# A change to a kernel

A Trainium2 kernel in Tile for eight cores. Each change is traced through the code before it is run; then its result is given, and at the end why.

## The inputs

From the reference program:

~~~python
D_MODEL = 1024
BATCH = 1
SEQ = 2048
DEPTH = 1
D_MIX = D_MODEL
D_RWKV = D_MIX // 2
D_CONV = D_MIX - D_RWKV
HEAD_SIZE = 64
N_RWKV_HEADS = D_RWKV // HEAD_SIZE
CONV_GROUPS = 8
CONV_WIDTH = 3
D_DECAY_LORA = 64
D_AAA_LORA = 64
D_GATE_LORA = 160
D_FF = -(-(8 * D_MODEL) // (3 * 256)) * 256
D_SHIFTED = 3 * D_RWKV + D_DECAY_LORA + D_AAA_LORA + D_GATE_LORA
D_IN = D_SHIFTED + 3 * D_CONV
LOG_DECAY_SCALE = 0.606531
RMS_EPS = 1e-6
GN_EPS = 64e-5
NORM_EPS = 1e-12
kernel_name = "hybrid_rwkv7_shortconv_encoder_block"
_drawn_inputs = setup_float32
def setup_float32(seed: int = 0) -> dict:
    key = jax.random.key(0)
    ks = jax.random.split(key, 32)
    def nrm(k, shape, scale):
        return jax.random.normal(k, shape, jnp.float32) * scale
    L = DEPTH
    return {
        "x": nrm(ks[0], (BATCH, SEQ, D_MODEL), 1.0),
        "norm1_w": 1.0 + nrm(ks[1], (L, D_MODEL), 0.02),
        "w_in": nrm(ks[2], (L, D_MODEL, D_IN), D_MODEL ** -0.5),
        "mu_shift": jax.random.uniform(ks[3], (L, D_SHIFTED), jnp.float32),
        "w_up_f": nrm(ks[4], (L, D_DECAY_LORA, D_RWKV), D_DECAY_LORA ** -0.5),
        "w0_f": nrm(ks[5], (L, D_RWKV), 1.0),
        "w_up_b": nrm(ks[6], (L, D_DECAY_LORA, D_RWKV), D_DECAY_LORA ** -0.5),
        "w0_b": nrm(ks[7], (L, D_RWKV), 1.0),
        "a_up_f": nrm(ks[8], (L, D_AAA_LORA, D_RWKV), D_AAA_LORA ** -0.5),
        "a0_f": nrm(ks[9], (L, D_RWKV), 0.5),
        "a_up_b": nrm(ks[10], (L, D_AAA_LORA, D_RWKV), D_AAA_LORA ** -0.5),
        "a0_b": nrm(ks[11], (L, D_RWKV), 0.5),
        "g_up": nrm(ks[12], (L, D_GATE_LORA, D_RWKV), D_GATE_LORA ** -0.5),
        "k_k": 0.85 + nrm(ks[13], (L, D_RWKV), 0.05),
        "k_a_f": 1.0 + nrm(ks[14], (L, D_RWKV), 0.05),
        "k_a_b": 1.0 + nrm(ks[15], (L, D_RWKV), 0.05),
        "r_k_f": nrm(ks[16], (L, N_RWKV_HEADS, HEAD_SIZE), 0.1),
        "r_k_b": nrm(ks[17], (L, N_RWKV_HEADS, HEAD_SIZE), 0.1),
        "gn_w": 1.0 + nrm(ks[18], (L, D_RWKV), 0.02),
        "gn_b": nrm(ks[19], (L, D_RWKV), 0.02),
        "conv_w": nrm(ks[20], (L, CONV_WIDTH, D_CONV), CONV_WIDTH ** -0.5),
        "w_out": nrm(ks[21], (L, D_MIX, D_MODEL), D_MIX ** -0.5),
        "norm2_w": 1.0 + nrm(ks[22], (L, D_MODEL), 0.02),
        "w_gate": nrm(ks[23], (L, D_MODEL, D_FF), D_MODEL ** -0.5),
        "w_up": nrm(ks[24], (L, D_MODEL, D_FF), D_MODEL ** -0.5),
        "w_down": nrm(ks[25], (L, D_FF, D_MODEL), D_FF ** -0.5),
        "norm_f_w": 1.0 + nrm(ks[26], (D_MODEL,), 0.02),
    }
def setup_float32(seed=0):
    import zlib
    import numpy as np
    out = dict(_drawn_inputs(seed))
    spreads = {}
    factors = {'k_k': 8.0,
     'k_a_f': 4.787,
     'k_a_b': 4.63,
     'gn_w': 8.0,
     'gn_b': 8.0,
     'norm2_w': 4.629,
     'norm_f_w': 2.801}
    for name, (base, spread) in spreads.items():
        noise = np.random.default_rng([zlib.crc32(name.encode()), seed]).standard_normal(out[name].shape)
        drawn = base * np.exp(spread * noise) if base else spread * noise
        out[name] = __import__('jax').numpy.asarray(drawn.astype(out[name].dtype))
    for name, factor in factors.items():
        out[name] = (out[name] * factor).astype(out[name].dtype)
    return out
def setup_inputs():
    return {k: jnp.asarray(v).astype(jnp.bfloat16) for k, v in setup_float32(0).items()}
~~~

## The kernel

This version passes the check below. Parts that the changes do not touch are left out, as marked.

~~~python
from concourse import mybir
from concourse.libnrt import PhysicalAddress, get_dma_mask_from_physical, logical_to_physical_core_id
import concourse.bass as bass
import concourse.tile as tile
BF = mybir.dt.bfloat16
F32 = mybir.dt.float32
AF = mybir.ActivationFunctionType
ALU = mybir.AluOpType
HC = 0.606531 / 2
GROUPS = [list(range(8))]
NS, NM, NQ = 25, 8, 14
def input_shard_spec():
    return {}
def kernel(tc, ins, outs):
    nc = tc.nc
    V, S, G, T = nc.vector, nc.scalar, nc.gpsimd, nc.tensor
    out_d = outs[0]
    ins = {k: v[tuple(slice(None) for _ in v.shape)] for k, v in ins.items()}
    def d2(name):
        ap = ins[name]
        return ap[0] if len(ap.shape) == 3 else ap
    persist = tc.alloc_tile_pool(name="persist", bufs=1)
    consts = persist
    left = "left"
    psum = tc.alloc_tile_pool(name="psum", bufs=1, space=bass.MemoryType.PSUM)
    def psj(name, shape=(128, 512), dt=F32):
        return psum.tile(list(shape), dt, name=name, tag="pj", bufs=2)
    def psy(name, shape=(128, 512), dt=F32):
        return psum.tile(list(shape), dt, name=name, tag="py", bufs=2)
    def psw(name, shape=(128, 512), dt=F32):
        return psum.tile(list(shape), dt, name=name, tag="pw", bufs=4)
    win_pool = tc.alloc_tile_pool(name="winp", bufs=1, side="right")
    wkv = tc.alloc_tile_pool(name="wkv", bufs=1)
    def P(name, shape, dt=BF):
        return persist.tile(list(shape), dt, name=name)
    def W(name, shape, dt=BF):
        n = 1
        for q in shape[1:]:
            n *= q
        n *= 2 if dt == BF else 4
        if n == 1024:
            return wkv.tile(list(shape), dt, name=name, tag='q', bufs=NQ)
        if n == 2048:
            return wkv.tile(list(shape), dt, name=name, tag="s", bufs=NS)
        if n == 4096:
            return wkv.tile(list(shape), dt, name=name, tag="m", bufs=NM)
        return wkv.tile(list(shape), dt, name=name)
    def WT(name, tag, bufs, shape, dt=BF):
        return wkv.tile(list(shape), dt, name=name, tag=tag, bufs=bufs)
# ... lines 50 to 65 left out
    cols = {}
    nrow = [0, 0]
    def prow_load(eng, g, key, n, src, width=128):
        cols[key] = 64 * g + nrow[g]
        eng.dma_start(prow[g][nrow[g]:nrow[g] + n, 0:width], src)
        nrow[g] += n
    def vec(name):
        ap = ins[name]
        if name.startswith("r_k"):
            return ap[0].rearrange("h k -> (h k)")
        return ap[0] if len(ap.shape) == 2 else ap
# ... lines 77 to 84 left out
    wkv_ = win_pool.tile([128, 2, 8, 516], BF, name="win_kv", tag="kv", bufs=1)
    def load_win(key, a, b):
        if key in "kv":
            t = wkv_[:, "kv".index(key), :, 0:512]
        else:
            t = win_pool.tile([128, 8, b - a], BF, name="win_" + key, tag="w" + key, bufs=1)
        nc.sync.dma_start(t[:], w_in[:, :, a:b])
        win[key] = t
    load_win("lora", 1536, 1824)
    load_win("k", 512, 1024)
    for nm in ("k_a_f", "k_a_b", "a0_f", "a0_b"):
        prow_load(nc.sync, 1, nm, 4, rows(nm))
    for nm in ("r_k_f", "r_k_b", "gn_w", "gn_b"):
        prow_load(nc.sync, 1, nm, 4, rows(nm))
    prow_load(nc.sync, 1, "conv", 12, d2("conv_w").rearrange("w (r c) -> (w r) c", c=128))
    prow_load(nc.sync, 1, "norm2_w", 8, rows("norm2_w"))
# ... lines 101 to 103 left out
    aup = W("aup", [128, 2, 512])
    nc.sync.dma_start(aup[64:128, 0, :], d2("a_up_f"))
    nc.sync.dma_start(aup[64:128, 1, :], d2("a_up_b"))
    w0r = W("w0r", [1, 2, 512])
    nc.sync.dma_start(w0r[:, 0, :], ins["w0_f"])
    nc.sync.dma_start(w0r[:, 1, :], ins["w0_b"])
    load_win("r", 0, 512)
    load_win("v", 1024, 1536)
    gup = W("gup", [128, 2, 512])
    nc.sync.dma_start(gup[:, 0, :], d2("g_up")[0:128, :])
    nc.sync.dma_start(gup[0:32, 1, :], d2("g_up")[128:160, :])
    load_win("gc", 2336, 2848)
    load_win("hh", 2848, 3360)
    load_win("gb", 1824, 2336)
    def asel(out, in_, pattern, base, cm, op, fill=0.0):
        G.affine_select(out=out, in_=in_, pattern=pattern, base=base, channel_multiplier=cm,
                        compare_op=op, fill=fill)
    ident = P("ident", [128, 128])
# ... lines 122 to 132 left out
    V.memset(tiny[:], 1e-30)
    def rms_rstd(out, ss, tmp, n):
        G.tensor_scalar(tmp, ss, 1.0 / 1024, 1e-6, ALU.mult, ALU.add)
        G.tensor_tensor(out, tmp, mhalf[0:tmp.shape[0], 0:n], ALU.pow)
# ... lines 137 to 139 left out
    arsd = W("arsd", [128, 1], F32)
# ... lines 141 to 147 left out
    rs1 = W("rs1", [128, 4], F32)
    S.activation(rs1[:, 0:2], ss[:, 0:2], AF.Abs_reciprocal_sqrt, bias=epsr[:], scale=1.0 / 1024)
    V.scalar_tensor_tensor(junk_v[0:2], xh[:], 1.0, xh[:], ALU.mult, ALU.mult, accum_out=ss[0:2, 2:3])
    S.activation(rs1[0:2, 2:3], ss[0:2, 2:3], AF.Abs_reciprocal_sqrt, bias=epsr[0:2], scale=1.0 / 1024)
    xn = W("xn", [128, 2, 1024])
    V.tensor_scalar(xn[:, 0, :], x_sb[:, 0, :], rs1[:, 0:1], None, ALU.mult)
    S.activation(xn[:, 1, :], x_sb[:, 1, :], AF.Copy, scale=rs1[:, 1:2])
    xhn = W("xhn", [2, 1024])
    xn_i = V.tensor_scalar(xhn[:], xh[:], rs1[0:2, 2:3], mask[:], ALU.mult, ALU.mult)
    cv = P("cv", [128, 128], F32)
    def cv_load(g):
        pcv = psj("pcv", [128, 64], BF)
        T.transpose(pcv[:], prow[g][:], ident[0:64, 0:64])
        V.tensor_copy(cv[:, 64 * g:64 * g + 64], pcv[:])
    def col(key, i=0):
        c = cols[key] + i
        return cv[:, c:c + 1]
    ia = tc.issue_after(xn_i.ins)
# ... lines 166 to 168 left out
    ia = tc.issue_after(xn_i.ins)
    ia.__enter__()
    nmu = W("nmu", [128, 15], F32)
    hmu = W("hmu", [128, 15], F32)
    c0 = cols["mu"]
# ... lines 174 to 177 left out
    for kt in range(8):
# ... lines 179 to 186 left out
    for kt in range(8):
        T.transpose(pth[:, kt, :], xhn[:, kt * 128:(kt + 1) * 128], ident[0:2, 0:2])
    c0 = cols["norm1_w"]
    V.tensor_tensor(hT[:, :, 0:258:257], pth[:], cv[:, c0:c0 + 8].unsqueeze(2).to_broadcast([128, 8, 2]), ALU.mult)
    bd = {1: ident}
    def blockones(b):
        t = W(f"bd{b}", [128, 128]) if b < 64 else P("bd64", [128, 128])
        asel(t[:], ones[:], [[-b, 128 // b], [0, b]], 0, 1, ALU.is_ge)
        asel(t[:], t[:], [[b, 128 // b], [0, b]], b - 1, -1, ALU.is_ge)
        bd[b] = t
    blockones(64)
    tri = {}
    for key, cmul, stp, base in (("Ui", -1, 1, 0), ("Di", 1, -1, 0), ("Us", -1, 1, -1), ("Ds", 1, -1, -1)):
# ... lines 200 to 202 left out
    ia = tc.issue_after(xn_i.ins)
    ia.__enter__()
    cmat = W("cmat", [128, 128])
    V.scalar_tensor_tensor(cmat[:], bd[64][:], -1.0 / 64, ident[:], ALU.mult, ALU.add)
    j64 = P("j64", [128, 128])
    V.tensor_scalar(j64[:], bd[64][:], 1.0 / 64, None, ALU.mult)
    orow = W("orow", [1, 128])
    G.memset(orow[:], 1.0)
    ia.__exit__(None, None, None)
    def proj(key, i, n=128):
        ps = psj("pj")
        for kt in range(8):
            T.matmul(ps[0:n, 0:258], lhsT=win[key][:, kt, i * 128:i * 128 + n], rhs=hT[:, kt, :],
                     start=(kt == 0), stop=(kt == 7))
        return ps
    pmt = [W(f"pmt{i}", [128, 256], F32) for i in range(3)]
    pmi = [0]
    def shifted(key, i, mi, out, n=128):
        ps = proj(key, i, n)
        pm = pmt[pmi[0] % 3]
        pmi[0] += 1
        S.activation(pm[0:n, :], ps[0:n, 1:257], AF.Copy, scale=nmu[0:n, mi:mi + 1])
        V.scalar_tensor_tensor(pm[0:n, :], ps[0:n, 0:256], hmu[0:n, mi:mi + 1], pm[0:n, :], ALU.mult, ALU.add)
        V.scalar_tensor_tensor(out, ps[0:n, 2:258], hmu[0:n, mi:mi + 1], pm[0:n, :], ALU.mult, ALU.add)
    def shifted4(key, mi, out):
        sd = WT("sd_" + key, "sd", 1, [128, 4, 258])
        for i in range(4):
            ps = proj(key, i)
            S.activation(out[:, i, :], ps[:, 1:257], AF.Copy, scale=nmu[:, mi + i:mi + i + 1])
            S.activation(sd[:, i, :], ps[:, 0:258], AF.Copy, scale=hmu[:, mi + i:mi + i + 1])
        V.tensor_tensor(out[:], out[:], sd[:, :, 0:256], ALU.add)
        V.tensor_tensor(out[:], out[:], sd[:, :, 2:258], ALU.add)
    kT = W("kT", [128, 4, 256])
    rT = WT("rT", "rT", 1, [128, 4, 256])
    vT = WT("vT", "vT", 1, [128, 4, 256])
    kkr = W("kkr", [128, 4, 256])
# ... lines 239 to 241 left out
    lx = W("lx", [128, 256])
    shifted("lora", 0, 12, lx[:])
    txw = W("txw", [64, 256])
    S.activation(txw[:], lx[0:64, :], AF.Tanh)
    cv_load(1)
    hka = W("hka", [128, 8], F32)
    oka = W("oka", [128, 8], F32)
    c0 = cols["k_a_f"]
    V.tensor_scalar(hka[:], cv[:, c0:c0 + 8], 0.5, None, ALU.mult)
    V.tensor_scalar(oka[:], cv[:, c0:c0 + 8], -0.5, 1.0, ALU.mult, ALU.add)
    ha0 = W("ha0", [128, 8], F32)
    c0 = cols["a0_f"]
    V.tensor_scalar(ha0[:], cv[:, c0:c0 + 8], 0.5, None, ALU.mult)
    chv = lambda q: q.rearrange("p h (c t) -> p h c t", t=64)
    PT = [W(f"PT{d}", [128, 4, 4]) for d in range(2)]
    Pt = [W(f"Pt{d}", [128, 4, 256]) for d in range(2)]
    Pin = [W(f"Pin{d}", [128, 4, 256]) for d in range(2)]
    th = [W(f"th{d}", [128, 2, 512]) for d in range(2)]
    ta = [W(f"ta{d}", [128, 4, 256]) for d in range(2)]
    for d in range(2):
        for t in range(2):
            pw_ = psy("pw_")
            T.matmul(pw_[:], lhsT=txw[:, t * 128:(t + 1) * 128], rhs=wup[:, d, :], start=True, stop=False)
            T.matmul(pw_[:], lhsT=orow[:], rhs=w0r[:, d, :], start=False, stop=True)
            S.activation(th[d][:, t, :], pw_[:], AF.Tanh, scale=0.5)
    for j in range(2):
        for d in range(2):
            trid = tri["Ui" if d == 0 else "Di"]
            pc = psw("pc", [128, 2, 2, 128])
            for a in range(2):
# ... lines 272 to 278 left out
    for d in range(2):
        for j in range(2):
            pa = psy("pa", [128, 2, 256])
            for a in range(2):
                hp = 2 * j + a
                T.matmul(pa[:, a, :], lhsT=aup[64:128, d, hp * 128:(hp + 1) * 128], rhs=lx[64:128, :], start=True, stop=True)
            for a in range(2):
                hp = 2 * j + a
                S.activation(ta[d][:, hp, :], pa[:, a, :], AF.Tanh, scale=0.5, bias=ha0[:, 4 * d + hp:4 * d + hp + 1])
        G.tensor_copy(PT[d][:], chv(Pt[d][:])[:, :, :, 63 if d == 0 else 0])
    for i in range(4):
        shifted("k", i, 4 + i, kT[:, i, :])
        V.tensor_scalar(kkr[:, i, :], kT[:, i, :], col("k_k", i), None, ALU.mult)
    for j in range(2):
# ... lines 293 to 295 left out
        T.matmul(pss[:], lhsT=bd[64][:], rhs=ksq[:, hs, :], start=True, stop=True)
        S.activation(kni[:, hs, :], pss[:], AF.Abs_reciprocal_sqrt, bias=tiny[:])
        V.scalar_tensor_tensor(kk[:, hs, :], kni[:, hs, :], 1e12, kkr[:, hs, :], ALU.min, ALU.mult)
    def compact(out, blk):
        V.tensor_copy(out[0:64], blk[0:64, 0:64])
        V.tensor_copy(out[64:128], blk[64:128, 64:128])
# ... lines 302 to 304 left out
    for key in tri:
# ... lines 306 to 308 left out
    cI = W("cI", [128, 64])
    compact(cI, ident)
    mK, mB, mL = [], [], []
# ... lines 312 to 324 left out
    lev = {}
# ... lines 326 to 330 left out
        for key in ("Us", "Ds"):
# ... lines 332 to 335 left out
    hb_of = lambda hb: slice(hb * 64, hb * 64 + 64)
    hidx = lambda hb, hp: 2 * hp + hb
    D2 = range(2)
    ts_ = lambda t: slice(t * 8, t * 8 + 8)
    bc = lambda m: m[:].unsqueeze(1).to_broadcast([128, 8, 64])
    AR = [W(f"ar{d}", [128, 4, 2, 256]) for d in D2]
    bt = [W(f"bt{d}", [128, 4, 256]) for d in D2]
    NL = [W(f"nl{d}", [128, 16, 64]) for d in D2]
    Q = [W(f"q{d}", [128, 16, 64]) for d in D2]
    X = [W(f"xx{d}", [128, 16, 64]) for d in D2]
    aa = [W(f"aa{d}", [128, 4, 256]) for d in D2]
    nlev1 = {}
    for key in ("Us", "Ds"):
        nlev1[key] = W("nlev1" + key, [128, 64])
        G.tensor_scalar(nlev1[key][:], lev[1, key][:], -1.0, None, ALU.mult)
    for d in D2:
# ... lines 352 to 358 left out
        for which in range(2):
            for hb in range(2):
# ... lines 361 to 368 left out
                V.tensor_tensor(dst[:].rearrange("p (t b h) c -> p t b h c", t=2, b=2)[:, :, hb], pg[:],
                                m[:].unsqueeze(1).unsqueeze(1).to_broadcast([128, 2, 4, 64]), ALU.mult)
        for t in range(2):
            G.tensor_tensor(X[d][:, ts_(t), :], NL[d][:, ts_(t), :], bc(lev[1, ("Ds", "Us")[d]]), ALU.mult)
            G.tensor_tensor(X[d][:, ts_(t), :], X[d][:, ts_(t), :], bc(cI), ALU.add)
            V.tensor_tensor(Q[d][:, ts_(t), :], Q[d][:, ts_(t), :], bc(cI), ALU.add)
    def half(ap, b, which):
        return ap.rearrange("p u (n w b) -> p u n w b", w=2, b=b)[:, :, :, which, :]
    streams = [(d, t) for d in D2 for t in range(2)]
    for b in (2, 4, 8, 16, 32):
        LL = WT("lb", "ly", 4, [128, 2, 16, 64])
        YY = WT("yy", "ly", 4, [128, 2, 16, 64])
        L = [LL[:, d] for d in D2]
        yy_ = [YY[:, d] for d in D2]
        for d, t in streams:
            u = ts_(t)
            (V if b == 2 else G).tensor_tensor(L[d][:, u, :], NL[d][:, u, :], bc(lev[b, ("Ds", "Us")[d]]), ALU.mult)
            py = psw("py", [128, 8, 64])
            for j in range(8):
                for cb in range(2):
                    T.matmul(py[hb_of(cb), j, :], lhsT=L[d][hb_of(cb), t * 8 + j, :], rhs=Q[d][hb_of(cb), t * 8 + j, :], start=True, stop=True)
            S.activation(yy_[d][:, u, :], py[:], AF.Copy)
        for d, t in streams:
            u = ts_(t)
            yh = half(yy_[d][:, u, :], b, 1 - d)
            xh_ = half(X[d][:, u, :], b, d)
# ... lines 395 to 400 left out
            if b < 32:
                px = psw("px", [128, 8, 32])
                for j in range(8):
                    for cb in range(2):
                        T.matmul(px[hb_of(cb), j, :], lhsT=yy_[d][hb_of(cb), t * 8 + j, :], rhs=xh_[hb_of(cb), j], start=True, stop=True)
                V.tensor_tensor(xh_, px[:].rearrange("p u (n b) -> p u n b", b=b), xh_, ALU.add)
    kd = [WT(f"kd{d}", f"kd{d}", 1, [128, 4, 256]) for d in D2]
    kt_ = [WT(f"kt{d}", f"kt{d}", 1, [128, 4, 256]) for d in D2]
    RHS = [W(f"rhs{d}", [128, 16, 128]) for d in D2]
    Ktk = [W(f"ktk{d}", [128, 2, 512]) for d in D2]
    BA = [W(f"ba{d}", [128, 16, 128]) for d in D2]
    NK = [W(f"nk{d}", [128, 16, 128]) for d in D2]
    for d in D2:
        for hp in range(4):
            V.tensor_scalar(kd[d][:, hp, :], ta[d][:, hp, :], hka[:, 4 * d + hp:4 * d + hp + 1],
                            oka[:, 4 * d + hp:4 * d + hp + 1], ALU.mult, ALU.add)
        V.tensor_tensor(kd[d][:], kd[d][:], kT[:], ALU.mult)
        V.tensor_tensor(kt_[d][:], kd[d][:], Pin[d][:], ALU.mult)
    shifted4("r", 0, rT)
    for d in D2:
        V.tensor_tensor(AR[d][:, :, 1, :], rT[:], Pt[d][:], ALU.mult)
        for t in range(2):
            for hb in range(2):
                u0 = t * 8 + hb * 4
                pg = psy("pg", [128, 4, 128])
                for hp in range(4):
                    for cb in range(2):
                        c = 2 * t + cb
                        T.matmul(pg[hb_of(cb), hp, :], lhsT=kt_[d][hb_of(hb), hp, c * 64:(c + 1) * 64],
                                 rhs=AR[d][hb_of(hb), hp, :, c * 64:(c + 1) * 64], start=True, stop=True)
                V.tensor_tensor(NK[d][:, u0:u0 + 4, :], pg[:], mK[d][:].unsqueeze(1).to_broadcast([128, 4, 128]), ALU.mult)
        for hb in range(2):
            pg = psy("pgb", [128, 2, 4, 64])
            for t in range(2):
                for hp in range(4):
                    for cb in range(2):
                        c = 2 * t + cb
                        T.matmul(pg[hb_of(cb), t, hp, :], lhsT=bt[d][hb_of(hb), hp, c * 64:(c + 1) * 64],
                                 rhs=AR[d][hb_of(hb), hp, 1, c * 64:(c + 1) * 64], start=True, stop=True)
            V.tensor_tensor(BA[d][:].rearrange("p (t b h) c -> p t b h c", t=2, b=2)[:, :, hb, :, 64:128], pg[:],
                            mB[d][:, 64:128].unsqueeze(1).unsqueeze(1).to_broadcast([128, 2, 4, 64]), ALU.mult)
    shifted4("v", 8, vT)
    oT = P("oT", [128, 8, 256])
    for i in range(4):
        pgc = proj("gc", i)
        gc = WT(f"gc{i}", "gc", 2, [128, 258])
        S.activation(gc[:], pgc[:, 0:258], AF.Copy)
        phh = proj("hh", i)
        uu = WT(f"uu{i}", "uu", 2, [128, 258])
        V.tensor_tensor(uu[:], phh[:, 0:258], gc[:], ALU.mult)
        cvt = WT(f"cvt{i}", "cvt", 2, [128, 256], F32)
        V.tensor_scalar(cvt[:], uu[:, 0:256], col("conv", i), None, ALU.mult)
        V.scalar_tensor_tensor(cvt[:], uu[:, 1:257], col("conv", 4 + i), cvt[:], ALU.mult, ALU.add)
        V.scalar_tensor_tensor(cvt[:], uu[:, 2:258], col("conv", 8 + i), cvt[:], ALU.mult, ALU.add)
        pgb = proj("gb", i)
        V.tensor_tensor(oT[:, 4 + i, :], pgb[:, 1:257], cvt[:], ALU.mult)
    vc = W("vc", [128, 2, 512])
    for t in range(2):
        pv = psy("pv")
        for i in range(4):
            T.matmul(pv[:, i * 128:(i + 1) * 128], lhsT=vT[:, i, t * 128:(t + 1) * 128], rhs=cmat[:], start=True, stop=True)
        S.activation(vc[:, t, :], pv[:], AF.Copy)
    for d in D2:
        for t in range(2):
            pA = psy("pA", [128, 1024], BF)
            for hp in range(4):
                T.transpose(pA[:, hp * 128:(hp + 1) * 128], AR[d][:, hp, 0, t * 128:(t + 1) * 128], ident[:])
                T.transpose(pA[:, 512 + hp * 128:512 + (hp + 1) * 128], kt_[d][:, hp, t * 128:(t + 1) * 128], ident[:])
            rv = RHS[d][:, t * 8:(t + 1) * 8, :].rearrange("p (b h) c -> p h b c", b=2)
            V.tensor_copy(rv[:, :, :, 0:64], pA[:, 0:512].rearrange("p (h b c) -> p h b c", h=4, b=2))
            S.activation(Ktk[d][:, t, :], pA[:, 512:1024], AF.Copy)
            pB = psy("pB", [128, 512], BF)
            for hp in range(4):
                T.transpose(pB[:, hp * 128:(hp + 1) * 128], bt[d][:, hp, t * 128:(t + 1) * 128], ident[:])
            S.activation(BA[d][:, t * 8:(t + 1) * 8, 0:64].rearrange("p (b h) c -> p h b c", b=2),
                         pB[:].rearrange("p (h b c) -> p h b c", h=4, b=2), AF.Copy, scale=-1.0)
    for d in range(2):
        for t in range(2):
            pn = psy("pn", [128, 8, 64])
            for hb in range(2):
                for hp in range(4):
                    u = t * 8 + hb * 4 + hp
                    h = hidx(hb, hp)
                    for cb in range(2):
                        T.matmul(pn[hb_of(cb), hb * 4 + hp, :], lhsT=NK[d][hb_of(cb), u, 0:64],
                                 rhs=vc[hb_of(cb), t, h * 64:(h + 1) * 64], start=True, stop=True)
            S.activation(RHS[d][:, t * 8:(t + 1) * 8, 64:128], pn[:], AF.Copy)
    WU = []
    WU = [WT(f"wu{d}", "ly", 4, [128, 16, 128]) for d in D2]
# ... lines 490 to 501 left out
    per = [(hp, hb) for hp in range(4) for hb in range(2)]
    MT = [W(f"mt{d}", [128, 2, 2, 4, 64]) for d in D2]
    BV = [W(f"bv{d}", [128, 2, 2, 4, 64]) for d in D2]
    GT = [W(f"gt{d}", [128, 2, 4, 2, 64]) for d in D2]
# ... lines 506 to 527 left out
    XS = [{}, {}]
# ... lines 529 to 557 left out
    every = win_pool.tile([128, 8, 1032], BF, name="every", tag="kv", bufs=1)
# ... lines 559 to 562 left out
    HT, YA = [], []
    for d in range(2):
        ya = W(f"ya{d}", [128, 2, 4, 2, 64])
        for cb in range(2):
# ... lines 567 to 591 left out
        for hp in range(4):
# ... lines 593 to 601 left out
    spre = win_pool.tile([128, 8, 8, 64], BF, name="spre", tag="wr", bufs=1)
# ... lines 603 to 621 left out
    for t in range(2):
        for hp in range(4):
            for d in range(2):
                for hb in range(2):
                    T.matmul(yb[t][hb_of(hb), hp, :, :], lhsT=xin[hb_of(hb), 4 * d + hp, :], rhs=HT[d][hb_of(hb), t, hp, :, :],
                             start=False, stop=(d == 1 and hp == 3))
    ee = W("ee", [128, 4, 256])
    e2 = W("e2", [128, 4, 256])
    for hp in range(4):
        V.tensor_scalar(ee[:, hp, :], kd[0][:, hp, :], col("r_k_f", hp), None, ALU.mult)
        V.tensor_scalar(e2[:, hp, :], kd[1][:, hp, :], col("r_k_b", hp), None, ALU.mult)
    V.tensor_tensor(ee[:], ee[:], e2[:], ALU.add)
    V.tensor_tensor(ee[:], ee[:], rT[:], ALU.mult)
    xg = W("xg", [128, 2, 256])
    shifted("lora", 1, 13, xg[:, 0, :])
    shifted("lora", 2, 14, xg[0:32, 1, :], n=32)
    sg = W("sg", [128, 2, 256])
    for j, n in ((0, 128), (1, 32)):
        S.activation(sg[0:n, j, :], xg[0:n, j, :], AF.Tanh, scale=0.5)
        V.tensor_scalar(sg[0:n, j, :], sg[0:n, j, :], 0.5, 0.5, ALU.mult, ALU.add)
    gs = W("gs", [128, 4, 256])
    gw = W("gw", [128, 4, 256])
    zz = W("zz", [128, 4, 256])
# ... lines 645 to 655 left out
    for hp in range(4):
        V.tensor_scalar(gw[:, hp, :], gs[:, hp, :], col("gn_w", hp), None, ALU.mult)
        V.tensor_scalar(zz[:, hp, :], zz[:, hp, :], col("gn_b", hp), None, ALU.add)
    V.tensor_tensor(zz[:], zz[:], gs[:], ALU.mult)
    gnt = win_pool.tile([128, 2, 3, 4, 128], BF, name="gnt", tag="wgc", bufs=1)
# ... lines 661 to 674 left out
    fa = tc.alloc_tile_pool(name="fa", bufs=1, side="right", reuse_waits="tile")
    gu = []
    def load_gu(f, t_):
        n = min(512, 2816 - f * 512)
        nc.sync.dma_start(t_[:, 0, :, 0:n], wg_d[:, :, f * 512:f * 512 + n])
        nc.sync.dma_start(t_[:, 1, :, 0:n], wu_d[:, :, f * 512:f * 512 + n])
        gu.append(t_)
    wout = fa.tile([128, 8, 1024], BF, name="wout", tag="gu", bufs=3)
    nc.sync.dma_start(wout[:], d2("w_out").rearrange("(k p) c -> p k c", p=128))
    for f in range(2):
        load_gu(f, fa.tile([128, 2, 8, 512], BF, name=f"gu{f}", tag="gu", bufs=3))
    wkv.release()
    fb = tc.alloc_tile_pool(name="fb", bufs=1, reuse_waits="tile")
    for f in range(2, 6):
        load_gu(f, fb.tile([128, 2, 8, 512 if f < 5 else 256], BF, name=f"gu{f}"))
    wdn_d = d2("w_down").rearrange("(k p) c -> p k c", p=128)
    wdn = []
    for f in range(11):
        w_ = fb.tile([128, 2, 1024], BF, name=f"wdn{f}")
        nc.sync.dma_start(w_[:], wdn_d[:, 2 * f:2 * f + 2, :])
        wdn.append(w_)
    x2 = fb.tile([128, 2, 1024], F32, name="x2")
    ss2 = fb.tile([128, 2, 8], F32, name="ss2")
    wf = fb.tile([128, 1024], BF, name="wf")
    nc.sync.dma_start(wf[:], ins["norm_f_w"].rearrange("(o f) -> o f", o=1).to_broadcast([128, 1024]))
    junk2 = fb.tile([128, 1024], BF, name="junk2")
    def sumsq(t, h, c):
        S.activation(junk2[:, h * 512:(h + 1) * 512], x2[:, t, h * 512:(h + 1) * 512], AF.Square, accum_out=ss2[:, t, c + h:c + h + 1])
    def rstd_act(t, c):
        V.tensor_scalar(ss2[:, t, c + 2:c + 3], ss2[:, t, c:c + 1], 1.0 / 1024, 1e-6, ALU.mult, ALU.add)
        S.activation(ss2[:, t, c + 3:c + 4], ss2[:, t, c + 1:c + 2], AF.Abs_reciprocal_sqrt, bias=ss2[:, t, c + 2:c + 3], scale=1.0 / 1024)
        return ss2[:, t, c + 3:c + 4]
    def rstd_pool(t, c):
        G.tensor_tensor(ss2[:, t, c:c + 1], ss2[:, t, c:c + 1], ss2[:, t, c + 1:c + 2], ALU.add)
        rms_rstd(ss2[:, t, c + 3:c + 4], ss2[:, t, c:c + 1], ss2[:, t, c + 2:c + 3], 1)
        return ss2[:, t, c + 3:c + 4]
    h2T = []
    for t in range(2):
        xn2 = fb.tile([128, 1024], BF, name="xn2", bufs=2)
        hh2 = fb.tile([128, 8, 128], BF, name=f"h2T{t}")
# ... lines 715 to 723 left out
        for kt in range(8):
# ... lines 725 to 731 left out
    x2w = fb.tile([128, 1024], F32, name="x2w")
    pid_o = nc.sync.partition_id()
    ov = out_d[0].rearrange("(r t p) f -> t p r f", r=8, t=2)
    for t in range(2):
        actT = fb.tile([128, 22, 128], BF, name="actT", bufs=2)
        for g in range(11):
# ... lines 738 to 744 left out
            sl = fb.tile([128, 2, 128], BF, name="sl", bufs=2)
            S.activation(sl[:], pgt[:, 0], AF.Silu)
            V.tensor_tensor(actT[:, 2 * g:2 * g + 2, :], pgt[:, 1], sl[:], ALU.mult)
        fin = fb.tile([128, 1024], BF, name=f"fin{t}")
# ... lines 749 to 759 left out
        gat = fa.tile([128, 8, 1024], BF, name=f"gat{t}", tag="gu", bufs=3)
# ... lines 761 to 783 left out
~~~

## The check

Each version is built for the chip and then run in the instruction-level simulator with its race detector on. The run must end, and the outputs must be finite and agree with the reference within bounds. A version can fail by a data race, a semaphore race, a deadlock, NaN or inf, wrong values, a read of memory that it has not written, or a refusal by the build. The simulator fills memory that was never written with NaN and refuses most reads of bytes that still belong to an earlier tile. Tile gives a tile its slot at its first write; tiles of one tag take their slots in the order in which the code first writes them, while other ready work may be reordered; a deadlock over slots is found when the kernel is built.

## Change 1, to the kernel above

~~~diff
--- before.py
+++ after.py
@@ -8,7 +8,7 @@
 ALU = mybir.AluOpType
 HC = 0.606531 / 2
 GROUPS = [list(range(8))]
-NS, NM, NQ = 25, 8, 14
+NS, NM, NQ = 24, 8, 11
 def input_shard_spec():
     return {}
 def kernel(tc, ins, outs):
@@ -92,7 +92,7 @@
         win[key] = t
     load_win("lora", 1536, 1824)
     load_win("k", 512, 1024)
-    for nm in ("k_a_f", "k_a_b", "a0_f", "a0_b"):
+    for nm in ("k_a_f", "k_a_b"):
         prow_load(nc.sync, 1, nm, 4, rows(nm))
     for nm in ("r_k_f", "r_k_b", "gn_w", "gn_b"):
         prow_load(nc.sync, 1, nm, 4, rows(nm))
@@ -107,6 +107,9 @@
     w0r = W("w0r", [1, 2, 512])
     nc.sync.dma_start(w0r[:, 0, :], ins["w0_f"])
     nc.sync.dma_start(w0r[:, 1, :], ins["w0_b"])
+    a0r = W("a0r", [1, 2, 512])
+    nc.sync.dma_start(a0r[:, 0, :], ins["a0_f"])
+    nc.sync.dma_start(a0r[:, 1, :], ins["a0_b"])
     load_win("r", 0, 512)
     load_win("v", 1024, 1536)
     gup = W("gup", [128, 2, 512])
@@ -149,6 +152,7 @@
     S.activation(rs1[:, 0:2], ss[:, 0:2], AF.Abs_reciprocal_sqrt, bias=epsr[:], scale=1.0 / 1024)
     V.scalar_tensor_tensor(junk_v[0:2], xh[:], 1.0, xh[:], ALU.mult, ALU.mult, accum_out=ss[0:2, 2:3])
     S.activation(rs1[0:2, 2:3], ss[0:2, 2:3], AF.Abs_reciprocal_sqrt, bias=epsr[0:2], scale=1.0 / 1024)
+    S.activation(arsd[0:2], rs1[0:2, 2:3], AF.Tanh)
     xn = W("xn", [128, 2, 1024])
     V.tensor_scalar(xn[:, 0, :], x_sb[:, 0, :], rs1[:, 0:1], None, ALU.mult)
     S.activation(xn[:, 1, :], x_sb[:, 1, :], AF.Copy, scale=rs1[:, 1:2])
@@ -206,7 +210,7 @@
     V.scalar_tensor_tensor(cmat[:], bd[64][:], -1.0 / 64, ident[:], ALU.mult, ALU.add)
     j64 = P("j64", [128, 128])
     V.tensor_scalar(j64[:], bd[64][:], 1.0 / 64, None, ALU.mult)
-    orow = W("orow", [1, 128])
+    orow = W("orow", [1, 256])
     G.memset(orow[:], 1.0)
     ia.__exit__(None, None, None)
     def proj(key, i, n=128):
@@ -217,19 +221,24 @@
         return ps
     pmt = [W(f"pmt{i}", [128, 256], F32) for i in range(3)]
     pmi = [0]
-    def shifted(key, i, mi, out, n=128):
+    def shifted(key, i, mi, out, n=128, eng=None):
         ps = proj(key, i, n)
         pm = pmt[pmi[0] % 3]
         pmi[0] += 1
-        S.activation(pm[0:n, :], ps[0:n, 1:257], AF.Copy, scale=nmu[0:n, mi:mi + 1])
+        if eng is None:
+            S.activation(pm[0:n, :], ps[0:n, 1:257], AF.Copy, scale=nmu[0:n, mi:mi + 1])
+        else:
+            eng.tensor_scalar(pm[0:n, :], ps[0:n, 1:257], nmu[0:n, mi:mi + 1], None, ALU.mult)
         V.scalar_tensor_tensor(pm[0:n, :], ps[0:n, 0:256], hmu[0:n, mi:mi + 1], pm[0:n, :], ALU.mult, ALU.add)
         V.scalar_tensor_tensor(out, ps[0:n, 2:258], hmu[0:n, mi:mi + 1], pm[0:n, :], ALU.mult, ALU.add)
     def shifted4(key, mi, out):
-        sd = WT("sd_" + key, "sd", 1, [128, 4, 258])
+        sd = WT("sd_" + key, "sd", 2, [128, 4, 258])
         for i in range(4):
             ps = proj(key, i)
             S.activation(out[:, i, :], ps[:, 1:257], AF.Copy, scale=nmu[:, mi + i:mi + i + 1])
             S.activation(sd[:, i, :], ps[:, 0:258], AF.Copy, scale=hmu[:, mi + i:mi + i + 1])
+        return sd
+    def shift_adds(out, sd):
         V.tensor_tensor(out[:], out[:], sd[:, :, 0:256], ALU.add)
         V.tensor_tensor(out[:], out[:], sd[:, :, 2:258], ALU.add)
     kT = W("kT", [128, 4, 256])
@@ -243,27 +252,25 @@
     shifted("lora", 0, 12, lx[:])
     txw = W("txw", [64, 256])
     S.activation(txw[:], lx[0:64, :], AF.Tanh)
-    cv_load(1)
-    hka = W("hka", [128, 8], F32)
-    oka = W("oka", [128, 8], F32)
-    c0 = cols["k_a_f"]
-    V.tensor_scalar(hka[:], cv[:, c0:c0 + 8], 0.5, None, ALU.mult)
-    V.tensor_scalar(oka[:], cv[:, c0:c0 + 8], -0.5, 1.0, ALU.mult, ALU.add)
-    ha0 = W("ha0", [128, 8], F32)
-    c0 = cols["a0_f"]
-    V.tensor_scalar(ha0[:], cv[:, c0:c0 + 8], 0.5, None, ALU.mult)
     chv = lambda q: q.rearrange("p h (c t) -> p h c t", t=64)
     PT = [W(f"PT{d}", [128, 4, 4]) for d in range(2)]
     Pt = [W(f"Pt{d}", [128, 4, 256]) for d in range(2)]
     Pin = [W(f"Pin{d}", [128, 4, 256]) for d in range(2)]
     th = [W(f"th{d}", [128, 2, 512]) for d in range(2)]
     ta = [W(f"ta{d}", [128, 4, 256]) for d in range(2)]
+    def kproj(i):
+        shifted("k", i, 4 + i, kT[:, i, :], eng=V)
+        V.tensor_scalar(kkr[:, i, :], kT[:, i, :], col("k_k", i), None, ALU.mult)
+    kproj(0)
+    kproj(1)
     for d in range(2):
         for t in range(2):
             pw_ = psy("pw_")
             T.matmul(pw_[:], lhsT=txw[:, t * 128:(t + 1) * 128], rhs=wup[:, d, :], start=True, stop=False)
-            T.matmul(pw_[:], lhsT=orow[:], rhs=w0r[:, d, :], start=False, stop=True)
+            T.matmul(pw_[:], lhsT=orow[:, 0:128], rhs=w0r[:, d, :], start=False, stop=True)
             S.activation(th[d][:, t, :], pw_[:], AF.Tanh, scale=0.5)
+    kproj(2)
+    kproj(3)
     for j in range(2):
         for d in range(2):
             trid = tri["Ui" if d == 0 else "Di"]
@@ -281,14 +288,10 @@
             pa = psy("pa", [128, 2, 256])
             for a in range(2):
                 hp = 2 * j + a
-                T.matmul(pa[:, a, :], lhsT=aup[64:128, d, hp * 128:(hp + 1) * 128], rhs=lx[64:128, :], start=True, stop=True)
-            for a in range(2):
-                hp = 2 * j + a
-                S.activation(ta[d][:, hp, :], pa[:, a, :], AF.Tanh, scale=0.5, bias=ha0[:, 4 * d + hp:4 * d + hp + 1])
+                T.matmul(pa[:, a, :], lhsT=aup[64:128, d, hp * 128:(hp + 1) * 128], rhs=lx[64:128, :], start=True, stop=False)
+                T.matmul(pa[:, a, :], lhsT=a0r[:, d, hp * 128:(hp + 1) * 128], rhs=orow[:], start=False, stop=True)
+            S.activation(ta[d][:, 2 * j:2 * j + 2, :], pa[:], AF.Tanh, scale=0.5)
         G.tensor_copy(PT[d][:], chv(Pt[d][:])[:, :, :, 63 if d == 0 else 0])
-    for i in range(4):
-        shifted("k", i, 4 + i, kT[:, i, :])
-        V.tensor_scalar(kkr[:, i, :], kT[:, i, :], col("k_k", i), None, ALU.mult)
     for j in range(2):
         hs = slice(2 * j, 2 * j + 2)
         V.tensor_tensor(ksq[:, hs, :], kkr[:, hs, :], kkr[:, hs, :], ALU.mult)
@@ -296,6 +299,8 @@
         T.matmul(pss[:], lhsT=bd[64][:], rhs=ksq[:, hs, :], start=True, stop=True)
         S.activation(kni[:, hs, :], pss[:], AF.Abs_reciprocal_sqrt, bias=tiny[:])
         V.scalar_tensor_tensor(kk[:, hs, :], kni[:, hs, :], 1e12, kkr[:, hs, :], ALU.min, ALU.mult)
+    sdr = shifted4("r", 0, rT)
+    sdv = shifted4("v", 8, vT)
     def compact(out, blk):
         V.tensor_copy(out[0:64], blk[0:64, 0:64])
         V.tensor_copy(out[64:128], blk[64:128, 64:128])
@@ -369,9 +374,131 @@
                 V.tensor_tensor(dst[:].rearrange("p (t b h) c -> p t b h c", t=2, b=2)[:, :, hb], pg[:],
                                 m[:].unsqueeze(1).unsqueeze(1).to_broadcast([128, 2, 4, 64]), ALU.mult)
         for t in range(2):
-            G.tensor_tensor(X[d][:, ts_(t), :], NL[d][:, ts_(t), :], bc(lev[1, ("Ds", "Us")[d]]), ALU.mult)
-            G.tensor_tensor(X[d][:, ts_(t), :], X[d][:, ts_(t), :], bc(cI), ALU.add)
-            V.tensor_tensor(Q[d][:, ts_(t), :], Q[d][:, ts_(t), :], bc(cI), ALU.add)
+            last = V.tensor_tensor(Q[d][:, ts_(t), :], Q[d][:, ts_(t), :], bc(cI), ALU.add)
+    for d in D2:
+        for t in range(2):
+            pxt = psy("pxt", [128, 8, 64])
+            for j in range(8):
+                for cb in range(2):
+                    T.matmul(pxt[hb_of(cb), j, :], lhsT=Q[d][hb_of(cb), t * 8 + j, :], rhs=cI[hb_of(cb), :], start=True, stop=True)
+            S.activation(X[d][:, ts_(t), :], pxt[:], AF.Copy)
+    kd = [WT(f"kd{d}", f"kd{d}", 1, [128, 4, 256]) for d in D2]
+    kt_ = [WT(f"kt{d}", f"kt{d}", 1, [128, 4, 256]) for d in D2]
+    RHS = [W(f"rhs{d}", [128, 16, 128]) for d in D2]
+    Ktk = [W(f"ktk{d}", [128, 2, 512]) for d in D2]
+    BA = [W(f"ba{d}", [128, 16, 128]) for d in D2]
+    NK = [W(f"nk{d}", [128, 16, 128]) for d in D2]
+    vc = W("vc", [128, 2, 512])
+    oT = P("oT", [128, 8, 256])
+    xg = WT("xg", "xg", 1, [128, 2, 256])
+    sg = WT("sg", "sg", 1, [128, 2, 256])
+    ia = tc.issue_after(last.ins)
+    ia.__enter__()
+    cv_load(1)
+    hka = W("hka", [128, 8], F32)
+    oka = W("oka", [128, 8], F32)
+    c0 = cols["k_a_f"]
+    V.tensor_scalar(hka[:], cv[:, c0:c0 + 8], 0.5, None, ALU.mult)
+    V.tensor_scalar(oka[:], cv[:, c0:c0 + 8], -0.5, 1.0, ALU.mult, ALU.add)
+    ia.__exit__(None, None, None)
+    def f_kd(d):
+        for hp in range(4):
+            V.tensor_scalar(kd[d][:, hp, :], ta[d][:, hp, :], hka[:, 4 * d + hp:4 * d + hp + 1],
+                            oka[:, 4 * d + hp:4 * d + hp + 1], ALU.mult, ALU.add)
+        V.tensor_tensor(kd[d][:], kd[d][:], kT[:], ALU.mult)
+        V.tensor_tensor(kt_[d][:], kd[d][:], Pin[d][:], ALU.mult)
+        V.tensor_tensor(AR[d][:, :, 1, :], rT[:], Pt[d][:], ALU.mult)
+    def f_nk(d, t, hb):
+        u0 = t * 8 + hb * 4
+        pg = psy("pg", [128, 4, 128])
+        for hp in range(4):
+            for cb in range(2):
+                c = 2 * t + cb
+                T.matmul(pg[hb_of(cb), hp, :], lhsT=kt_[d][hb_of(hb), hp, c * 64:(c + 1) * 64],
+                         rhs=AR[d][hb_of(hb), hp, :, c * 64:(c + 1) * 64], start=True, stop=True)
+        V.tensor_tensor(NK[d][:, u0:u0 + 4, :], pg[:], mK[d][:].unsqueeze(1).to_broadcast([128, 4, 128]), ALU.mult)
+    def f_ba(d, hb):
+        pg = psy("pgb", [128, 2, 4, 64])
+        for t in range(2):
+            for hp in range(4):
+                for cb in range(2):
+                    c = 2 * t + cb
+                    T.matmul(pg[hb_of(cb), t, hp, :], lhsT=bt[d][hb_of(hb), hp, c * 64:(c + 1) * 64],
+                             rhs=AR[d][hb_of(hb), hp, 1, c * 64:(c + 1) * 64], start=True, stop=True)
+        V.tensor_tensor(BA[d][:].rearrange("p (t b h) c -> p t b h c", t=2, b=2)[:, :, hb, :, 64:128], pg[:],
+                        mB[d][:, 64:128].unsqueeze(1).unsqueeze(1).to_broadcast([128, 2, 4, 64]), ALU.mult)
+    def f_vc(t):
+        pv = psy("pv")
+        for i in range(4):
+            T.matmul(pv[:, i * 128:(i + 1) * 128], lhsT=vT[:, i, t * 128:(t + 1) * 128], rhs=cmat[:], start=True, stop=True)
+        S.activation(vc[:, t, :], pv[:], AF.Copy)
+    def f_tr(d, t):
+        pA = psy("pA", [128, 1024], BF)
+        for hp in range(4):
+            T.transpose(pA[:, hp * 128:(hp + 1) * 128], AR[d][:, hp, 0, t * 128:(t + 1) * 128], ident[:])
+            T.transpose(pA[:, 512 + hp * 128:512 + (hp + 1) * 128], kt_[d][:, hp, t * 128:(t + 1) * 128], ident[:])
+        rv = RHS[d][:, t * 8:(t + 1) * 8, :].rearrange("p (b h) c -> p h b c", b=2)
+        V.tensor_copy(rv[:, :, :, 0:64], pA[:, 0:512].rearrange("p (h b c) -> p h b c", h=4, b=2))
+        S.activation(Ktk[d][:, t, :], pA[:, 512:1024], AF.Copy)
+    def f_trb(d, t):
+        pB = psy("pB", [128, 512], BF)
+        for hp in range(4):
+            T.transpose(pB[:, hp * 128:(hp + 1) * 128], bt[d][:, hp, t * 128:(t + 1) * 128], ident[:])
+        S.activation(BA[d][:, t * 8:(t + 1) * 8, 0:64].rearrange("p (b h) c -> p h b c", b=2),
+                     pB[:].rearrange("p (h b c) -> p h b c", h=4, b=2), AF.Copy, scale=-1.0)
+    def f_nv(d, t):
+        pn = psy("pn", [128, 8, 64])
+        for hb in range(2):
+            for hp in range(4):
+                u = t * 8 + hb * 4 + hp
+                h = hidx(hb, hp)
+                for cb in range(2):
+                    T.matmul(pn[hb_of(cb), hb * 4 + hp, :], lhsT=NK[d][hb_of(cb), u, 0:64],
+                             rhs=vc[hb_of(cb), t, h * 64:(h + 1) * 64], start=True, stop=True)
+        S.activation(RHS[d][:, t * 8:(t + 1) * 8, 64:128], pn[:], AF.Copy)
+    cvs = {}
+    def f_gc(i):
+        pgc = proj("gc", i)
+        cvs[i] = WT(f"gc{i}", "gc", 2, [128, 258])
+        S.activation(cvs[i][:], pgc[:, 0:258], AF.Copy)
+    def f_hh(i):
+        phh = proj("hh", i)
+        uu = WT(f"uu{i}", "uu", 2, [128, 258])
+        V.tensor_tensor(uu[:], phh[:, 0:258], cvs[i][:], ALU.mult)
+        cvt = WT(f"cvt{i}", "cvt", 2, [128, 256], F32)
+        V.tensor_scalar(cvt[:], uu[:, 0:256], col("conv", i), None, ALU.mult)
+        V.scalar_tensor_tensor(cvt[:], uu[:, 1:257], col("conv", 4 + i), cvt[:], ALU.mult, ALU.add)
+        V.scalar_tensor_tensor(cvt[:], uu[:, 2:258], col("conv", 8 + i), cvt[:], ALU.mult, ALU.add)
+        cvs[i] = cvt
+    def f_gb(i):
+        pgb = proj("gb", i)
+        V.tensor_tensor(oT[:, 4 + i, :], pgb[:, 1:257], cvs[i][:], ALU.mult)
+    def f_xg(q):
+        n = (128, 32)[q]
+        shifted("lora", 1 + q, 13 + q, xg[0:n, q, :], n=n)
+        S.activation(sg[0:n, q, :], xg[0:n, q, :], AF.Tanh, scale=0.5)
+        V.tensor_scalar(sg[0:n, q, :], sg[0:n, q, :], 0.5, 0.5, ALU.mult, ALU.add)
+    dense = []
+    for i in range(4):
+        dense += [(f_gc, i), (f_hh, i), (f_gb, i)]
+    dense += [(f_xg, 0), (f_xg, 1)]
+    light = [(shift_adds, rT, sdr), (f_kd, 0), (f_kd, 1), (shift_adds, vT, sdv)]
+    for d in D2:
+        light += [(f_nk, d, t, hb) for t in range(2) for hb in range(2)]
+        light += [(f_ba, d, hb) for hb in range(2)]
+    light += [(f_vc, 0), (f_vc, 1)]
+    light += [(f, d, t) for d in D2 for t in range(2) for f in (f_tr, f_trb)]
+    light += [(f_nv, d, t) for d in D2 for t in range(2)]
+    slots = [0]
+    def fill(last=False):
+        k = slots[0]
+        slots[0] += 1
+        n = 32
+        for lst, tot in ((dense, 14), (light, 30)):
+            want = tot - (0 if last else max(0, tot - (k + 1) * tot // n))
+            while lst and tot - len(lst) < want:
+                f = lst.pop(0)
+                f[0](*f[1:])
     def half(ap, b, which):
         return ap.rearrange("p u (n w b) -> p u n w b", w=2, b=b)[:, :, :, which, :]
     streams = [(d, t) for d in D2 for t in range(2)]
@@ -382,12 +509,13 @@
         yy_ = [YY[:, d] for d in D2]
         for d, t in streams:
             u = ts_(t)
-            (V if b == 2 else G).tensor_tensor(L[d][:, u, :], NL[d][:, u, :], bc(lev[b, ("Ds", "Us")[d]]), ALU.mult)
+            G.tensor_tensor(L[d][:, u, :], NL[d][:, u, :], bc(lev[b, ("Ds", "Us")[d]]), ALU.mult)
             py = psw("py", [128, 8, 64])
             for j in range(8):
                 for cb in range(2):
                     T.matmul(py[hb_of(cb), j, :], lhsT=L[d][hb_of(cb), t * 8 + j, :], rhs=Q[d][hb_of(cb), t * 8 + j, :], start=True, stop=True)
             S.activation(yy_[d][:, u, :], py[:], AF.Copy)
+            fill()
         for d, t in streams:
             u = ts_(t)
             yh = half(yy_[d][:, u, :], b, 1 - d)
@@ -404,88 +532,8 @@
                     for cb in range(2):
                         T.matmul(px[hb_of(cb), j, :], lhsT=yy_[d][hb_of(cb), t * 8 + j, :], rhs=xh_[hb_of(cb), j], start=True, stop=True)
                 V.tensor_tensor(xh_, px[:].rearrange("p u (n b) -> p u n b", b=b), xh_, ALU.add)
-    kd = [WT(f"kd{d}", f"kd{d}", 1, [128, 4, 256]) for d in D2]
-    kt_ = [WT(f"kt{d}", f"kt{d}", 1, [128, 4, 256]) for d in D2]
-    RHS = [W(f"rhs{d}", [128, 16, 128]) for d in D2]
-    Ktk = [W(f"ktk{d}", [128, 2, 512]) for d in D2]
-    BA = [W(f"ba{d}", [128, 16, 128]) for d in D2]
-    NK = [W(f"nk{d}", [128, 16, 128]) for d in D2]
-    for d in D2:
-        for hp in range(4):
-            V.tensor_scalar(kd[d][:, hp, :], ta[d][:, hp, :], hka[:, 4 * d + hp:4 * d + hp + 1],
-                            oka[:, 4 * d + hp:4 * d + hp + 1], ALU.mult, ALU.add)
-        V.tensor_tensor(kd[d][:], kd[d][:], kT[:], ALU.mult)
-        V.tensor_tensor(kt_[d][:], kd[d][:], Pin[d][:], ALU.mult)
-    shifted4("r", 0, rT)
-    for d in D2:
-        V.tensor_tensor(AR[d][:, :, 1, :], rT[:], Pt[d][:], ALU.mult)
-        for t in range(2):
-            for hb in range(2):
-                u0 = t * 8 + hb * 4
-                pg = psy("pg", [128, 4, 128])
-                for hp in range(4):
-                    for cb in range(2):
-                        c = 2 * t + cb
-                        T.matmul(pg[hb_of(cb), hp, :], lhsT=kt_[d][hb_of(hb), hp, c * 64:(c + 1) * 64],
-                                 rhs=AR[d][hb_of(hb), hp, :, c * 64:(c + 1) * 64], start=True, stop=True)
-                V.tensor_tensor(NK[d][:, u0:u0 + 4, :], pg[:], mK[d][:].unsqueeze(1).to_broadcast([128, 4, 128]), ALU.mult)
-        for hb in range(2):
-            pg = psy("pgb", [128, 2, 4, 64])
-            for t in range(2):
-                for hp in range(4):
-                    for cb in range(2):
-                        c = 2 * t + cb
-                        T.matmul(pg[hb_of(cb), t, hp, :], lhsT=bt[d][hb_of(hb), hp, c * 64:(c + 1) * 64],
-                                 rhs=AR[d][hb_of(hb), hp, 1, c * 64:(c + 1) * 64], start=True, stop=True)
-            V.tensor_tensor(BA[d][:].rearrange("p (t b h) c -> p t b h c", t=2, b=2)[:, :, hb, :, 64:128], pg[:],
-                            mB[d][:, 64:128].unsqueeze(1).unsqueeze(1).to_broadcast([128, 2, 4, 64]), ALU.mult)
-    shifted4("v", 8, vT)
-    oT = P("oT", [128, 8, 256])
-    for i in range(4):
-        pgc = proj("gc", i)
-        gc = WT(f"gc{i}", "gc", 2, [128, 258])
-        S.activation(gc[:], pgc[:, 0:258], AF.Copy)
-        phh = proj("hh", i)
-        uu = WT(f"uu{i}", "uu", 2, [128, 258])
-        V.tensor_tensor(uu[:], phh[:, 0:258], gc[:], ALU.mult)
-        cvt = WT(f"cvt{i}", "cvt", 2, [128, 256], F32)
-        V.tensor_scalar(cvt[:], uu[:, 0:256], col("conv", i), None, ALU.mult)
-        V.scalar_tensor_tensor(cvt[:], uu[:, 1:257], col("conv", 4 + i), cvt[:], ALU.mult, ALU.add)
-        V.scalar_tensor_tensor(cvt[:], uu[:, 2:258], col("conv", 8 + i), cvt[:], ALU.mult, ALU.add)
-        pgb = proj("gb", i)
-        V.tensor_tensor(oT[:, 4 + i, :], pgb[:, 1:257], cvt[:], ALU.mult)
-    vc = W("vc", [128, 2, 512])
-    for t in range(2):
-        pv = psy("pv")
-        for i in range(4):
-            T.matmul(pv[:, i * 128:(i + 1) * 128], lhsT=vT[:, i, t * 128:(t + 1) * 128], rhs=cmat[:], start=True, stop=True)
-        S.activation(vc[:, t, :], pv[:], AF.Copy)
-    for d in D2:
-        for t in range(2):
-            pA = psy("pA", [128, 1024], BF)
-            for hp in range(4):
-                T.transpose(pA[:, hp * 128:(hp + 1) * 128], AR[d][:, hp, 0, t * 128:(t + 1) * 128], ident[:])
-                T.transpose(pA[:, 512 + hp * 128:512 + (hp + 1) * 128], kt_[d][:, hp, t * 128:(t + 1) * 128], ident[:])
-            rv = RHS[d][:, t * 8:(t + 1) * 8, :].rearrange("p (b h) c -> p h b c", b=2)
-            V.tensor_copy(rv[:, :, :, 0:64], pA[:, 0:512].rearrange("p (h b c) -> p h b c", h=4, b=2))
-            S.activation(Ktk[d][:, t, :], pA[:, 512:1024], AF.Copy)
-            pB = psy("pB", [128, 512], BF)
-            for hp in range(4):
-                T.transpose(pB[:, hp * 128:(hp + 1) * 128], bt[d][:, hp, t * 128:(t + 1) * 128], ident[:])
-            S.activation(BA[d][:, t * 8:(t + 1) * 8, 0:64].rearrange("p (b h) c -> p h b c", b=2),
-                         pB[:].rearrange("p (h b c) -> p h b c", h=4, b=2), AF.Copy, scale=-1.0)
-    for d in range(2):
-        for t in range(2):
-            pn = psy("pn", [128, 8, 64])
-            for hb in range(2):
-                for hp in range(4):
-                    u = t * 8 + hb * 4 + hp
-                    h = hidx(hb, hp)
-                    for cb in range(2):
-                        T.matmul(pn[hb_of(cb), hb * 4 + hp, :], lhsT=NK[d][hb_of(cb), u, 0:64],
-                                 rhs=vc[hb_of(cb), t, h * 64:(h + 1) * 64], start=True, stop=True)
-            S.activation(RHS[d][:, t * 8:(t + 1) * 8, 64:128], pn[:], AF.Copy)
-    WU = []
+            fill()
+    fill(True)
     WU = [WT(f"wu{d}", "ly", 4, [128, 16, 128]) for d in D2]
     for q in range(4):
         for d in D2:
@@ -625,23 +673,16 @@
                 for hb in range(2):
                     T.matmul(yb[t][hb_of(hb), hp, :, :], lhsT=xin[hb_of(hb), 4 * d + hp, :], rhs=HT[d][hb_of(hb), t, hp, :, :],
                              start=False, stop=(d == 1 and hp == 3))
-    ee = W("ee", [128, 4, 256])
-    e2 = W("e2", [128, 4, 256])
+    late = win_pool.tile([128, 4, 4, 256], BF, name="late", tag="whh", bufs=1)
+    late2 = win_pool.tile([128, 4096], BF, name="late2", tag="wgc", bufs=1)
+    ee, e2, gs, gw = (late[:, q] for q in range(4))
+    zz = late2[:, 3072:4096].rearrange("p (h s) -> p h s", h=4)
+    gnt = late2[:, 0:3072].rearrange("p (t q h s) -> p t q h s", t=2, q=3, h=4)
     for hp in range(4):
         V.tensor_scalar(ee[:, hp, :], kd[0][:, hp, :], col("r_k_f", hp), None, ALU.mult)
         V.tensor_scalar(e2[:, hp, :], kd[1][:, hp, :], col("r_k_b", hp), None, ALU.mult)
-    V.tensor_tensor(ee[:], ee[:], e2[:], ALU.add)
-    V.tensor_tensor(ee[:], ee[:], rT[:], ALU.mult)
-    xg = W("xg", [128, 2, 256])
-    shifted("lora", 1, 13, xg[:, 0, :])
-    shifted("lora", 2, 14, xg[0:32, 1, :], n=32)
-    sg = W("sg", [128, 2, 256])
-    for j, n in ((0, 128), (1, 32)):
-        S.activation(sg[0:n, j, :], xg[0:n, j, :], AF.Tanh, scale=0.5)
-        V.tensor_scalar(sg[0:n, j, :], sg[0:n, j, :], 0.5, 0.5, ALU.mult, ALU.add)
-    gs = W("gs", [128, 4, 256])
-    gw = W("gw", [128, 4, 256])
-    zz = W("zz", [128, 4, 256])
+    V.tensor_tensor(ee, ee, e2, ALU.add)
+    V.tensor_tensor(ee, ee, rT[:], ALU.mult)
     for j in range(2):
         hs = slice(2 * j, 2 * j + 2)
         pgu = psj("pgu", [128, 2, 256])
@@ -656,8 +697,7 @@
     for hp in range(4):
         V.tensor_scalar(gw[:, hp, :], gs[:, hp, :], col("gn_w", hp), None, ALU.mult)
         V.tensor_scalar(zz[:, hp, :], zz[:, hp, :], col("gn_b", hp), None, ALU.add)
-    V.tensor_tensor(zz[:], zz[:], gs[:], ALU.mult)
-    gnt = win_pool.tile([128, 2, 3, 4, 128], BF, name="gnt", tag="wgc", bufs=1)
+    V.tensor_tensor(zz, zz, gs, ALU.mult)
     for t in range(2):
         tsl = slice(t * 128, t * 128 + 128)
         ybv = yb[t][:].rearrange("p h b s -> p h (b s)")
~~~

### Trace

1. The diff in order:
   - `NS, NM, NQ` goes to 24, 8, 11.
   - `a0_f`/`a0_b` leave `prow[1]`. `a0r` [1,2,512] is loaded (2048 B, tag `s`).
   - A Tanh into `arsd[0:2]` is added, and `orow` widens to 256.
   - `shifted` gains `eng`. `shifted4` returns `sd` (tag `sd`, 2 bufs), and `shift_adds` is split off.
   - `cv_load(1)`, `hka` and `oka` move later, and `ha0` goes. `kproj` runs around the `pw_` matmuls.
   - `pa` gets a bias matmul and one Tanh for both halves. The r and v projections move early.
   - `X` now comes from PSUM `pxt`.
   - The later phase becomes closures run by `fill()`. `L` always runs on GpSimd.
   - `ee`, `e2`, `gs`, `gw` move to tag `whh`; `zz` and `gnt` share tag `wgc`.

2. Space. Two counts shrink: one 2048 B slot and three 1024 B slots, 5120 B. Added: a second `sd` (4·258·2 = 2064 B), `xg` and `sg` at 1024 B each, and 256 B for `orow`, 4368 B in all. The left side does not grow. `late` is 4·4·256·2 = 8192 B, equal to `win_hh` (8·512·2). `late2` is 4096·2 = 8192 B, equal to `win_gc`, and its parts 0:3072 and 3072:4096 are disjoint.

3. Can tag `s` with 24 slots deadlock? Live in the inversion: `gup`, `kT`, `Pt`×2, `Pin`×2, `ta`×2, `bt`×2, `NL`×2, `Q`×2, `X`×2, which is 16. Adding `aa`×2, `kk`, `Ktk`×2 and `vc` gives 22. That fits the visible part. Tag `m`: `AR`, `RHS`, `BA`, `NK`, two each, is 8; `xn` is dead by then. For `q`, `xg` and `sg` have left and `pmt` now dies inside the fills; other users sit in omitted lines, so no shortage is shown.

4. `prow[1]` and `cv`. `cols` is computed from `nrow`, so later keys shift consistently; `k_a_f` and `k_a_b` stay adjacent for the 8-column slice. Is `col("k_k", i)` read in `kproj` before its columns exist? The `k_k` load is in omitted lines. The printed group-1 loads do not include it, so nothing shows it in the delayed half. `col("conv", i)` is first read in `f_hh`, traced after `cv_load(1)`, and that orders it.

5. The added Tanh reads `rs1[0:2, 2:3]`, written by the line above it. `kproj` on VectorE takes one PSUM input and an SBUF scalar, and writes SBUF: legal.

6. `X`. For j, cb the matmul computes Q^T·cI, so `X` is the transpose of `Q` after the identity add; `last` and its siblings write `Q` first. Output partitions and row tile are both `hb_of(cb)`, so the two row tiles write different quadrants. The formation of `NL` and `Q` is partly omitted, but the transposed pair is consistent with the masks "Ds"/"Us". No fault shows here.

7. The schedule. `fill()` is called 8 times per level, 5 levels, 40 calls. `want` is (k+1)·tot//32. At k=0: dense 0, light 0. At k=2: dense 42//32 = 1, light 90//32 = 2. At k=31: 14 and 30. Later calls keep tot. Dense has 4·3+2 = 14. Light has 4 + 2·(4+2) + 2 + 8 + 4 = 30. Both constants match. `shift_adds` on rT precedes `f_kd`; vT is added before `f_vc`; `f_nv` follows `f_nk` and `f_vc`; `f_hh(i)` follows `f_gc(i)`. Each closure finishes its PSUM tile before returning, so no PSUM tile is held across fills.

8. `late` waits for the last `hh` projection and `late2` for the last `gc` one; both end before `fill(True)` returns. `late[:, q]` is [128,4,256], matching the uses.

9. The bias in `pa`. The lines are `T.matmul(pa[:, a, :], lhsT=aup[64:128, ...], rhs=lx[64:128, :], start=True, stop=False)` then `T.matmul(pa[:, a, :], lhsT=a0r[...], rhs=orow[:], start=False, stop=True)`. Shapes: [64,128]×[64,256], then [1,128]×[1,256], into 256 fp32 columns. For a=0 the group closes before the a=1 `start`, so the bit clearing does no harm. The value is tanh(0.5·(u+a0)), equal to the old 0.5 scale with the `ha0` bias.

10. Which rows of the array do the two matmuls use? The first takes operands at partitions 64..127, row groups 2 and 3. The second takes partition 0, row group 0. Both write partitions 0..127 of one bank, at the same addresses. The Trainium skill's PSUM page says different row tiles may not access one bank at the same time, and that software must synchronise them; it reports a collision or wrong sums for two such TensorE writes into one bank and quadrant. Its measurement is for row tiles of one tiling mode; here the heights are 64 and 1, so that exact case is not stated.

11. Does anything order the pair? Both are on the TensorE queue. Tile supplies queue order only between two TensorE instructions, which is not enough across row tiles of one tiling mode. The data dependence is the accumulation itself, and no other engine sits between them. Before the change, `pa` was written only from rows 64..127, and `ha0` entered through the activation.

12. Comparison with the similar `pw_` bias: `txw` is at partitions 0..63 and `orow` at 0, so the row groups overlap and the second cannot run beside the first. Elsewhere the kernel keeps row tiles apart: `pg` and `pgb` use a separate PSUM tile per `hb`, and `py`, `px`, `pn` put row tile cb into output quadrants cb. The `pa` pair is the printed place that breaks this. It runs for d=0, j=0, a=0 through d=1, j=1, a=1, eight times.

13. Weighing. Space, slots, fill order and values close on the printed lines. What remains is the pair into `pa` from disjoint row tiles, a PSUM conflict that nothing orders, on every schedule that issues them next to each other. The doubt is whether the differing tile heights keep them apart. The forecast is a data race in PSUM, met at the first `pa` bank.

Verdict before the run: it fails with a data race (chance of passing: 40 in 100).

### Result

The version passed the check.

## Why change 1 passed

A near version was refused by the build:

~~~text
ValueError: Not enough space for pool "wkv" with 146.03125 kb per partition, max_allocated=0 in MemoryType.SB. There was 145.84375 kb per partition left
Pool allocated at kernel.py:44
~~~

From that version to this one:

~~~diff
--- before.py
+++ after.py
@@ -9,5 +9,5 @@
 HC = 0.606531 / 2
 GROUPS = [list(range(8))]
-NS, NM, NQ = 24, 8, 12
+NS, NM, NQ = 24, 8, 11
 def input_shard_spec():
     return {}
~~~

The place most likely to break is the SBUF budget of `wkv`. The near version differs only in `NQ`, and `W` uses it as `bufs=NQ` for every 1024-byte tile. With 12 it was refused: 146.03125 kb asked, 145.84375 kb left, 192 bytes too many.

`NS, NM, NQ = 24, 8, 11` removes one slot of 1024 bytes. The pool then needs 145.03125 kb and 832 bytes remain. That sum follows from the message and the code.

The smaller counts pay for the growth. One `s` slot and three `q` slots give back 5120 bytes. The second `sd` buffer costs 2064, the own tags of `xg` and `sg` 2048, and the wider `orow` 256, while the removed `ha0` returns 32.

Fewer slots could have deadlocked, but the build found none. Likely helps are that `xg` and `sg` left `q`, and that `ee`, `e2`, `gs`, `gw` and `zz` left `s` for `late` and `late2`. `late` has the 8192 bytes of the `hh` weights and `late2` the 8192 of the `gc` weights, so the right-side pool does not grow there.

The fills close too: 40 calls, with 14 and 30 items popped in list order by the 32nd. The simulator accepted the bias pair in `pa`; that settles nothing about the chip.

The trace in hindsight. Step 13 turned the pair of step 10 into a race "on every schedule". Step 10 had already written that the Trainium skill's PSUM page measured "row tiles of one tiling mode"; here `aup[64:128, ...]` is 64 rows high and `a0r` one row at partition 0. The step assumed that the measurement carries over and that the check models it.

The printed code gave reason for doubt: the tile heights differ, 64 rows against one, so the pair is outside the measured case of row tiles of one tiling mode. The PSUM page's broader warning about row tiles remains, so the chip's behaviour for this mixed pair is not run.

Step 2 reached the right sign but omitted the removed `ha0`, 32 bytes. The fall is 784 bytes before padding, not 752. It also did not ask how thin the budget was.

Step 3 found no shortage shown in `q` only by naming what left it. It did not count `q` tiles against 11, so that point stayed open.

To carry over. When a change trades slot counts for tiles with their own tags, add up both sides in bytes, removed tiles included. Apply a measured hazard between row tiles only as far as its stated condition, and keep the chip question apart from what the check reports.
